# A change to a kernel

A Trainium2 kernel in raw Bass for eight cores. Each change is traced through the code before it is run; then its result is given, and at the end why.

## The inputs

From the reference program:

~~~python
D_MODEL = 1024
BATCH = 2
SEQ = 8192
DEPTH = 2
DEC_BATCH = 128
DEC_SEQ = 8
PAST_LEN = 16384
N_A_LAYERS = DEPTH // 2
N_B_LAYERS = DEPTH - N_A_LAYERS
HEAD_DIM = 64
N_HEADS = D_MODEL // HEAD_DIM
N_KV_HEADS = N_HEADS // 4
GROUP = N_HEADS // N_KV_HEADS
WINDOW = 128
Q_BLOCK = 128
ROPE_THETA = 500000.0
ROT_DIM = HEAD_DIM // 4
CONV_WIDTH = 3
D_FF = 2816
N_SUB = 3
EPS = 1e-6
NEG = -1e30
def setup_inputs(seed: int = 0) -> dict:
    key = jax.random.key(seed)
    ks = jax.random.split(key, 26)
    f32 = jnp.float32
    D = D_MODEL
    w_buf = min(WINDOW, PAST_LEN)
    def nrm(k, shape, scale):
        return jax.random.normal(k, shape, f32) * scale
    return {
        'x_prompt': nrm(ks[0], (BATCH, SEQ, D), 1.0),
        'x_sample': nrm(ks[1], (DEC_BATCH, DEC_SEQ, D), 1.0),
        'state_conv': nrm(ks[2], (N_A_LAYERS, DEC_BATCH, CONV_WIDTH - 1, D), 1.0),
        'cache_k_win': nrm(ks[3], (DEC_BATCH, w_buf, N_KV_HEADS, HEAD_DIM), 1.0),
        'cache_v_win': nrm(ks[4], (DEC_BATCH, w_buf, N_KV_HEADS, HEAD_DIM), 1.0),
        'c_prompt': nrm(ks[5], (BATCH, D), 1.0),
        'c_sample': nrm(ks[6], (DEC_BATCH, D), 1.0),
        'norm_g': 1.0 + nrm(ks[7], (DEPTH, N_SUB, D), 0.02),
        'w_ada': nrm(ks[8], (DEPTH, D, 3 * N_SUB * D), 0.5 * D ** -0.5),
        'b_ada': nrm(ks[9], (DEPTH, 3 * N_SUB * D), 0.02),
        'w_ffn_gate': nrm(ks[10], (DEPTH, 2, D, D_FF), D ** -0.5),
        'w_ffn_up': nrm(ks[11], (DEPTH, 2, D, D_FF), D ** -0.5),
        'w_ffn_down': nrm(ks[12], (DEPTH, 2, D_FF, D), D_FF ** -0.5),
        'conv_w_in': nrm(ks[13], (N_A_LAYERS, D, 3 * D), D ** -0.5),
        'conv_w': nrm(ks[14], (N_A_LAYERS, CONV_WIDTH, D), CONV_WIDTH ** -0.5),
        'conv_w_out': nrm(ks[15], (N_A_LAYERS, D, D), D ** -0.5),
        'kv_norm_g': 1.0 + nrm(ks[16], (D,), 0.02),
        'w_ada_kv': nrm(ks[17], (D, 2 * D), 0.5 * D ** -0.5),
        'b_ada_kv': nrm(ks[18], (2 * D,), 0.02),
        'w_k': nrm(ks[19], (D, N_KV_HEADS * HEAD_DIM), D ** -0.5),
        'w_v': nrm(ks[20], (D, N_KV_HEADS * HEAD_DIM), D ** -0.5),
        'attn_w_q': nrm(ks[21], (N_B_LAYERS, D, N_HEADS * HEAD_DIM), D ** -0.5),
        'attn_sinks': nrm(ks[22], (N_B_LAYERS, N_HEADS), 1.0),
        'attn_w_o': nrm(ks[23], (N_B_LAYERS, N_HEADS * HEAD_DIM, D), (N_HEADS * HEAD_DIM) ** -0.5),
        'final_norm_g': 1.0 + nrm(ks[24], (D,), 0.02),
    }
~~~

## The kernel

This version passes the check below. Parts that the changes do not touch are left out, as marked.

~~~python
import numpy as np
from contextlib import ExitStack
import concourse.bass as bass
import concourse.mybir as mybir
from concourse.bass_utils import run_bass_kernel_spmd
F32 = mybir.dt.float32
BF16 = mybir.dt.bfloat16
AF = mybir.ActivationFunctionType
ALU = mybir.AluOpType
D = 1024
DFF = 2816
NCORE = 8
T = 2306
SLOT = 12288
EPS = 1e-6
NEG = -1e30
NG0, KVG, FNG, BADA, CW, FLAG, SINK, SINKS, NSINK, NSINKS, NV = 0, 48, 56, 64, 224, 248, 249, 265, 269, 285, 269
MCOLS = 880
MUSED = 760
class Tile:
    def __init__(self, ti, c0, n, samp):
        self.ti, self.c0, self.n, self.samp = ti, c0, n, samp
        self.p0, self.pn = c0 + samp, n - samp
T0 = [Tile(0, 0, 258, 128)] + [Tile(1 + k, 258 + 512 * k, 512, 0) for k in range(4)]
T1 = [Tile(0, 0, 128, 128)] + T0[1:]
EARLY = [0, 1, 2, 3, 4]
LATE = [1, 2, 3, 4, 0]
TABLES = (54, 55)
SUBS = [(0, 0), (0, 1), (0, 2), "kv", (1, 0), (1, 1), (1, 2)]
MODSLOT = {(0, 0): 0, (0, 1): 1, (0, 2): 2, "kv": 0, (1, 0): 1, (1, 1): 2, (1, 2): 0, "final": 0}
BANKS = {"G": (0, 1), "U": (2, 3), "D": (4, 5, 6), "N": (7,), "S": (1, 2, 3, 4), "P": (0,)}
class Unit:
    def __init__(self, kind, t=None, i=0, part=None, norm=None, k=0):
        self.kind, self.t, self.i, self.part, self.norm, self.k = kind, t, i, part, norm, k
class Norm:
    def __init__(self, sub, no):
        self.sub, self.no, self.ab = sub, no, no % 2
def weave(lead, trail):
    out, n = [], len(lead)
    for a, u in enumerate(lead):
        out.append(u)
        out += trail[len(trail) * a // n:len(trail) * (a + 1) // n]
    return out
def make_order():
    parts, order = [], []
    later = {}
    clock = [0]
    ada_units = []
    def part(kind, **kw):
        p = dict(kind=kind, load=len(parts), **kw)
        parts.append(p)
        return p
    def ffn(layer, w, sizes, tiles, orders):
        f0 = 0
        out = []
        for F, o in zip(sizes, orders):
            out.append(part("ffn", layer=layer, which=w, f0=f0, F=F, tiles=[tiles[x] for x in o]))
            f0 += F
        return out
# ... lines 60 to 66 left out
    ao = part("attno", tiles=[T1[x] for x in LATE])
    f11 = ffn(1, 1, (4, 4, 2, 4, 4, 4), T1, [[1, 2, 0, 3, 4]] + [LATE] * 5)
    norms = {s: Norm(s, n) for n, s in enumerate(SUBS + ["final"])}
# ... lines 70 to 77 left out
    queue = []
    def squares(nm, t):
        out = []
        for j in range(8):
            out.append(Unit("sq", t, j, norm=nm))
            out[-1].pool = nm.sub not in ((1, 2), "final") and (nm.sub != (0, 0) or t.ti > 1)
            if j:
                out.append(Unit("nm", t, j - 1, norm=nm))
        return out + [Unit("nm", t, 7, norm=nm)]
    def to_h(nm, t):
        if nm.sub == "final":
            return [Unit("rs", t, norm=nm)], [Unit("yo", t, j, norm=nm) for j in range(8)]
        out = [Unit("hh", t, j, norm=nm) for j in range(8)] if t.pn else []
        return [Unit("rs", t, norm=nm)], out + ([Unit("hs", t, norm=nm)] if t.samp else [])
    def at(step, early, late):
        e, l = later.setdefault(step, ([], []))
        e += early
        l += late
    def adas(n):
        out = []
        for _ in range(min(n, len(queue))):
            u = queue.pop(0)
            out.append(u)
            if u.k + 2 < n_ada and u.k not in TABLES:
                out.append(Unit("aload", k=u.k + 2))
            if u.i == len(ada_of[u.norm.sub]) - 1 and u.norm.no:
                out.append(Unit("md", norm=u.norm))
        return out
    def emit(main, n_adas=0):
        early, late = later.pop(clock[0], ([], []))
        side = early + late + adas(n_adas)
        clock[0] += 1
        if not main:
            order.extend(side)
            return
        order.extend(weave(main, side))
    prev = []
    def normal(parts_, make, nxt, ada_rate, lag=2):
        nonlocal prev
        for pi, p in enumerate(parts_):
            for ti, t in enumerate(p["tiles"]):
                lead, trail = make(p, t)
                main = weave(lead, prev)
                if p["kind"] == "ffn" and p["layer"] == 1 and p["which"] == 0 and p["f0"] == 4 and ti == 2:
                    main.insert(0, Unit("mload"))
                if ti == 1 and 1 <= p["load"] and p["load"] + 1 < len(parts):
                    main.insert(len(main) // 2, Unit("load", part=parts[p["load"] + 1]))
                prev = trail
                if pi == len(parts_) - 1 and nxt:
                    hand_on(nxt, t, lag)
                emit(main, ada_rate(clock[0]))
    def hand_on(nxt, t, lag=2):
        tt = T1[t.ti] if nxt == "final" or (nxt != "kv" and nxt[0] == 1) else t
        at(clock[0] + lag, [], squares(norms[nxt], tt))
        a, b = to_h(norms[nxt], tt)
        at(clock[0] + lag + 1, a, b)
    def ffn_step(p, t):
        return [Unit("gu", t, f, p) for f in range(p["F"])], [Unit("dn", t, i, p) for i in range(8)]
    def conv_step(p, t):
        return [Unit("cina", t, 0, p), Unit("cinb", t, 0, p), Unit("cina", t, 1, p), Unit("cinb", t, 1, p)], [Unit("co", t, i, p) for i in range(8)]
    order.append(Unit("load", part=f00[0]))
    g = [ffn_step(f00[0], t) for t in T0]
    S = [squares(norms[0, 0], t) for t in T0]
    RH = [to_h(norms[0, 0], t) for t in T0]
    order.extend(S[0] + RH[0][0])
    order.extend(ada_of[0, 0][:8] + [Unit("aload", k=8), Unit("aload", k=9), Unit("md", norm=norms[0, 0])])
    order.extend(RH[0][1] + S[1] + RH[1][0])
    queue += ada_of[0, 0][8:] + ada_of[0, 1]
    order.extend(weave(g[0][0], RH[1][1]))
    order.extend(weave(g[1][0], S[2]) + [Unit("load", part=f00[1])] + adas(4))
    order.extend(weave(g[0][1], RH[2][0] + RH[2][1]))
    order.extend(weave(weave(g[2][0], g[1][1]), S[3] + RH[3][0] + RH[3][1]))
    order.extend(weave(weave(g[3][0], g[2][1]), S[4] + RH[4][0] + RH[4][1]))
    order.extend(weave(g[4][0], g[3][1]))
    prev = g[4][1]
    normal(f00[1:], ffn_step, (0, 1), lambda c: 1 if c % 2 == 0 else 0)
    queue += ada_of[0, 2]
    normal(cv, conv_step, (0, 2), lambda c: 1 if len(queue) else 0)
    order.append(Unit("cso"))
    queue += ada_of["kv"] + ada_of[1, 0]
    normal(f01[:-1], ffn_step, None, lambda c: 1 if len(queue) else 0)
    L = [ffn_step(f01[-1], T0[x]) for x in LATE]
    K = [[Unit("kk", T0[x], c, kv) for c in range(2)] + [Unit("vv", T0[x], b, kv) for b in range(4 if x else 2)] for x in LATE]
    F = [ffn_step(f10[0], T1[x]) for x in LATE]
    SS = [squares(norms["kv"], T0[x]) for x in LATE]
    RH = [to_h(norms["kv"], T0[x]) for x in LATE]
    H1 = [to_h(norms[1, 0], T1[x])[1] for x in LATE]
    order.extend(weave(L[0][0], prev))
    order.extend(weave(L[1][0], L[0][1] + [Unit("load", part=f10[0])]))
    order.extend(weave(weave(L[2][0], L[1][1]), SS[0] + RH[0][0]))
    order.extend(weave(weave(L[3][0], L[2][1]), RH[0][1] + SS[1]))
    order.extend(weave(K[0] + L[3][1], RH[1][0] + RH[1][1]))
    order.extend(weave(L[4][0], H1[0] + SS[2]))
    order.extend(weave(K[1] + weave(F[0][0], L[4][1]), RH[2][0] + RH[2][1] + H1[1]))
    order.extend(weave(K[2] + weave(F[1][0], F[0][1]), SS[3] + RH[3][0] + RH[3][1] + H1[2]))
    order.extend(weave(K[3] + weave(F[2][0], F[1][1]), SS[4] + RH[4][0] + RH[4][1] + H1[3]))
    order.extend(weave(K[4] + weave(F[3][0], F[2][1]), H1[4] + [Unit("load", part=f10[1])] + [Unit("aload", k=k + 2) for k in TABLES]))
    order.extend(weave(F[4][0], F[3][1]))
    prev = F[4][1]
    queue += ada_of[1, 1] + ada_of[1, 2]
    normal(f10[1:], ffn_step, (1, 1), lambda c: 1 if len(queue) else 0)
    def q_units(t, kcs):
        return [Unit("qq", t, 4 * kc + j, aq) for kc in kcs for j in range(4)]
    q0 = q_units(T1[1], (0,))
    emit(weave(q0, prev), 12)
    order.append(Unit("load", part=ao))
    prev = []
    stream = []
    def att(s):
        out = []
        for lag, stage in ((0, 0), (1, 1), (3, 2), (4, 3)):
            if 0 <= s - lag < len(stream):
                out.append(stream[s - lag][stage])
        return out
    phases = [(T1[1], 0), (T1[1], 1), (T1[2], 0), (T1[2], 1), (T1[0], 0), (T1[3], 1), (T1[3], 0), (T1[4], 1), (T1[4], 0)]
    for t, kc in phases:
        for k in range(4 if t.ti == 0 else 8):
            stream.append([Unit(x, t, k, part=ao, k=len(stream)) for x in ("as", "ar", "at", "av")])
            for u in stream[-1]:
                u.kc = kc
    own_q = {0: (1,), 2: (1,), 5: (0,), 7: (0,)}
    next_q = {1: (T1[2], (0,)), 3: (T1[0], (0, 1)), 4: (T1[3], (1,)), 6: (T1[4], (1,))}
    o_proj = {2: T1[1], 4: T1[2], 5: T1[0], 7: T1[3]}
    s = 0
    for pi, (t, kc) in enumerate(phases):
        n = 4 if t.ti == 0 else 8
        fill = {k: [] for k in range(n)}
        if pi in own_q:
            for k, u in enumerate(q_units(t, own_q[pi])):
                fill[k // 2].append(u)
        if pi in next_q:
            qs = q_units(*next_q[pi])
            for k, u in enumerate(qs):
                fill[k * n // len(qs)].append(u)
        if pi in o_proj:
            for k in range(8):
                fill[3 + k * (n - 3) // 8].append(Unit("oo", o_proj[pi], k, ao))
            hand_on((1, 2), o_proj[pi], 1)
        if pi == 7:
            fill[3].append(Unit("load", part=f11[0]))
        main = []
        for k in range(n):
            main += att(s) + fill[k]
            s += 1
        emit(main)
    for _ in range(4):
        order.extend(att(s))
        s += 1
    prev = [Unit("oo", T1[4], k, ao) for k in range(8)]
    hand_on((1, 2), T1[4], 1)
    normal(f11, ffn_step, "final", lambda c: 0)
    emit(prev)
    for _ in range(3):
        emit([])
    return order, parts, ada_of
def bank_use(u):
    if u.kind == "gu":
        return {"G": 1, "U": 1}
    if u.kind == "cina":
        return {"G": 1, "U": 2}
    if u.kind in ("dn", "co", "oo", "ada", "kk", "vv", "qq"):
        return {"D": 1}
    if u.kind == "as":
        return {"S": 2}
    if u.kind == "at":
        return {"P": 1}
    if u.kind == "av":
        return {"D": 1 if u.t.samp or u.i % 2 == 1 else 0}
    return {}
def build():
    nc = bass.Bass("TRN2", target_bir_lowering=False, dynamic_dma_scratch_size=4096)
    es = ExitStack()
    with es:
        def sem(name):
            return es.enter_context(nc.semaphore(name))
        def din(name, shape):
            return nc.dram_tensor(name, shape, F32, kind="ExternalInput").ap()
        def dout(name, shape):
            return nc.dram_tensor(name, shape, F32, kind="ExternalOutput").ap()
        xin = din("xin", [128, 8, T])
        cin = din("cin", [128, 8, 17])
# ... lines 259 to 283 left out
        def sb(name, shape, dt):
            return es.enter_context(nc.sbuf_tensor(name, shape, dt))
        X = sb("X", [128, 8, T], F32)
        Hb = sb("Hb", [128, 8, T], BF16)
        RING = [sb("ring%d" % i, [128, SLOT], BF16) for i in range(2)]
        ADAR = [sb("adar%d" % i, [128, 2048], BF16) for i in range(2)]
        MODALL = sb("MODALL", [128, 3, 24, 17], F32)
        MODS = [MODALL[:, i, :, :] for i in range(3)]
        MASKS = MODALL[:, :, :, :].rearrange("p s c b -> p (s c b)").bitcast(BF16)[:, 816:816 + MCOLS]
        SC = sb("SC", [128, 8, 17], BF16)
        Ab = [sb("Ab%d" % i, [128, 8, 17], F32) for i in range(2)]
        Gb = sb("Gb", [128, 8, 17], F32)
        VEC = sb("VEC", [128, NV + 20], F32)
        IDB = sb("IDB", [128, 128], BF16)
        ONES = sb("ONES", [128, 128], BF16)
        AB = [sb("ab%d" % i, [128, 4, 512], BF16) for i in range(2)]
        SG = [sb("sg%d" % i, [128, 512], F32) for i in range(2)]
        TMPA = sb("TMPA", [128, 1536], F32)
        TMP = [TMPA[:, 512 * i:512 * i + 512] for i in range(3)]
        RST = sb("RST", [128, 128], F32)
        SQ = [sb("sq%d" % i, [128, 512], BF16) for i in range(2)]
        STAT = sb("STAT", [128, 4, 6, 4], F32)
        PR = [sb("pr%d" % i, [128, 1024], BF16) for i in range(2)]
        KV = sb("KV", [128, 9220], BF16)
        RS = [sb("rs%d" % i, [128, 512], F32) for i in range(2)] + [PR[1][:, :].bitcast(F32)]
        KT = KV[:, 0:2 * T].rearrange("p (c t) -> p c t", c=2)
        V = KV[:, 2 * T:2 * T + 4608].rearrange("p (b d) -> p b d", b=18)
        KVF = KV[:, :].bitcast(F32)
        UB = [[KVF[:, (2 * jl + s) * 516:(2 * jl + s + 1) * 516] for s in range(2)] for jl in range(2)]
        CVB = [KVF[:, 2064 + 512 * i:2576 + 512 * i] for i in range(2)]
        SCS = KVF[:, 3088:3344].rearrange("p (j c) -> p j c", j=8)
        CSOS = KVF[:, 3344:3600].rearrange("p (j c) -> p j c", j=8)
        CSOP = KVF[:, 3600:3616].rearrange("p (j c) -> p j c", j=8)
        ZB = [PR[i][:, :].rearrange("p (c n) -> p c n", c=2) for i in range(2)]
        KO = PR[0][:, 0:512].bitcast(F32).rearrange("p (c n) -> p c n", c=2)
        VO = PR[0][:, 512:1024].bitcast(F32)
        PB = [ADAR[i // 2][:, i % 2 * 1024:i % 2 * 1024 + 1024].rearrange("p (i t k) -> p i t k", i=4, t=2) for i in range(4)]
        XB = X[:, :, :].rearrange("p a b -> p (a b)").bitcast(BF16).rearrange("p (a b) -> p a b", a=8)
        PT = [PR[i][:, :].rearrange("p (i q) -> p i q", i=8) for i in range(2)] + [XB[:, :, 256 + 128 * i:384 + 128 * i] for i in range(2)]
        QT = [AB[i] for i in range(2)]
        QZ = AB[0][:, :, :].rearrange("p a b -> p (a b)").rearrange("p (c b e j q) -> p c b e j q", c=2, b=16, e=2, j=4)
        bk = [es.enter_context(nc.psum_tensor("bk%d" % i, [128, 512], F32)) for i in range(8)]
        def bank(cls, n):
            return bk[d_bank[n] if cls == "D" else BANKS[cls][n % len(BANKS[cls])]]
        g_full, g_read = sem("g_full"), sem("g_read")
        u_full, u_read = sem("u_full"), sem("u_read")
        d_full, d_read = sem("d_full"), sem("d_read")
# ... lines 331 to 348 left out
        order, parts, ada_of = make_order()
        def s3(ap):
            return ap.rearrange("p (b i) -> p b i", b=16)
        def bc8(ap16):
            return ap16.unsqueeze(2).broadcast_to([128, 16, 8])
        def slot(part):
            return RING[part["load"] % 2]
        def ffn_w(part):
            s, n = slot(part), part["F"] * 128
            return (s[:, 0:8 * n].rearrange("p (k f) -> p k f", k=8), s[:, 8 * n:16 * n].rearrange("p (k f) -> p k f", k=8),
                    s[:, 16 * n:24 * n].rearrange("p (f d) -> p f d", f=part["F"]))
        def conv_w(part):
            s = slot(part)
            return [s[:, q * 2048:(q + 1) * 2048].rearrange("p (k f) -> p k f", k=8) for q in range(3)] + [s[:, 6144:8192].rearrange("p (c d) -> p c d", c=2)]
        def kv_w(part):
            s = slot(part)
            return s[:, 6144:8192].rearrange("p (k d) -> p k d", k=8), s[:, 8192:10240].rearrange("p (k d) -> p k d", k=8)
        def attn_w(part):
            s = slot(part)
            w = s[:, 0:8192].rearrange("p (k d) -> p k d", k=8)
            if part["kind"] == "attnq":
                return w, s[:, 8192:12288].rearrange("p (c b k) -> p c b k", c=2, b=16)
            return w, s[:, 8192:12288].rearrange("p (b d) -> p b d", b=16)
        def loads(part):
            s, kind = slot(part), part["kind"]
            if kind == "ffn":
                n = part["F"] * 3072
                src = wffn_d[part["layer"]][part["which"]][part["f0"] * 128 * 3072:(part["f0"] + part["F"]) * 128 * 3072].rearrange("(p f) -> p f", p=128)
                both = [(s[:, 6144:10240], wkv_d)] if "with_kv" in part else []
                return [(s[:, a * n // 3:(a + 1) * n // 3], src[:, a * n // 3:(a + 1) * n // 3]) for a in range(3)] + both
            if kind == "conv":
                return [(s[:, a:a + 4096], wconv_d[part["p"]][:, a:a + 4096]) for a in (0, 4096)]
            w, c = (wq_d, kct_d) if kind == "attnq" else (wo_d, vct_d)
            return [(s[:, 0:4096], w[:, 0:4096]), (s[:, 4096:8192], w[:, 4096:8192]), (s[:, 8192:12288], c)]
        ring_at, filled = {}, [0, 0]
        for p in parts:
            filled[p["load"] % 2] += 16 * len(loads(p))
            ring_at[p["load"]] = filled[p["load"] % 2]
        def ada_w(k):
            s = RING[1][:, k * 2048:(k + 1) * 2048] if k < 6 else ADAR[k % 2][:, :]
            return s.rearrange("p (k f) -> p k f", k=8)
        def rope_tab(u):
            return ADAR[u.tbl % 2][:, :].bitcast(F32).rearrange("p (a b) -> p a b", a=2)
        at = {"G": 0, "U": 0, "D": 0, "S": 0, "P": 0}
        n_ab = n_sg = n_h = n_hs = n_xs = n_tmp = n_sq = n_rs = n_k = n_q = n_kr = n_tap = n_y = n_hh = 0
        ab_of, ab_end, ab_uend = {}, {}, {}
        tmp_free, sg_free, rs_of, rs_free, sums_no = {}, {}, {}, {}, {}
        h_now, h_read, x_now, ada_d = {}, {}, {}, {}
        z_end, z_no = {}, {}
        sq_of, n_sq_by = {}, [0, 0]
        ab_md, mod_md = {}, {}
        qt_u = {0: 0, 1: 0}
        kv_tbl, q_tbl = {}, {}
        pt_free = {}
        part_end = {}
        d_bank, d_prev, d_last = {}, {}, {}
        first_s = [n for n, u in enumerate(order) if u.kind == "as"][0]
        last_oo = [n for n, u in enumerate(order) if u.kind == "oo"][-1]
        for t in T0:
            for j in range(8):
                x_now[t.ti, j] = (x_in[t.ti], 16)
        for place, u in enumerate(order):
            u.G, u.U, u.D, u.S, u.P = at["G"], at["U"], at["D"], at["S"], at["P"]
            for c, n in bank_use(u).items():
                at[c] += n
                if c == "D" and n:
                    b = BANKS["D"][1 + u.D % 2] if first_s <= place <= last_oo else BANKS["D"][u.D % 3]
                    d_bank[u.D], d_prev[u.D] = b, d_last.get(b)
                    d_last[b] = u.D
                if c == "S" and u.S == 0:
                    s4_free = d_last[BANKS["S"][3]] + 1
            ti = u.t.ti if u.t else None
            if u.part:
                part_end[u.part["load"]] = (at["U"], at["D"])
            if u.kind in ("gu", "cina", "kk", "vv", "qq"):
                u.h = dict(h_now[ti])
                h_read[ti] = (u_full, u.U + 1) if u.kind == "gu" else ((u_full, u.U + 2) if u.kind == "cina" else (d_full, u.D + 1))
            if u.kind == "gu":
                if u.i == 0:
                    ab_of[u.part["load"], ti] = n_ab
                    n_ab += 1
                u.ab = ab_of[u.part["load"], ti]
                ab_uend[u.ab] = u.U + 1
                u.abfree = ab_end.get(u.ab - 2, 0)
# ... lines 433 to 436 left out
            if u.kind == "dn":
                u.ab = ab_of[u.part["load"], ti]
                ab_end[u.ab] = u.D + 1
            if u.kind == "cina":
                if u.i == 0:
                    z_no[u.part["load"], ti] = len(z_no)
                u.z = z_no[u.part["load"], ti]
                if ti:
                    n_tap += 1
                u.tap = n_tap
                u_b = u.U + 1
            if u.kind == "cinb":
                u.U, u.z, u.tap = u_b - 1, z_no[u.part["load"], ti], n_tap
                ab_uend["z", u.z] = u.U + 2
                u.zfree = z_end.get(u.z - 2, 0)
            if u.kind == "co":
                u.z = z_no[u.part["load"], ti]
                z_end[u.z] = u.D + 1
            if u.kind in ("dn", "co", "oo"):
                u.xs_before = n_xs
                if u.t.samp:
                    n_xs += 1
                    u.xs = n_xs
                    x_now[ti, u.i] = (xs_done, n_xs)
                else:
                    x_now[ti, u.i] = (d_read, u.D + 1)
            if u.kind == "oo":
                h_read[ti] = (d_full, u.D + 1)
            if u.kind == "sq":
                if u.i == 0:
                    sums_no[u.norm.no, ti] = n_sq // 8
# ... lines 468 to 472 left out
            if u.kind == "nm":
                u.N = sums_no[u.norm.no, ti]
                u.no = 8 * u.N + u.i
            if u.kind == "rs":
                u.no = n_rs
                n_rs += 1
                if u.norm.sub == "kv":
                    u.rs = [1, 2, 3, 4, 0].index(ti) % 3
                else:
                    u.rs = n_rs % 2
                rs_of[u.norm.sub, ti] = (u.rs, u.no)
                u.free = rs_free.get(u.rs)
            if u.kind in ("hh", "hs", "yo"):
                u.rs, u.rsno = rs_of["kv" if u.norm.sub == (1, 0) else u.norm.sub, ti]
            if u.kind in ("hh", "hs"):
                u.hfree = h_read.get(ti)
                if u.kind == "hh":
# ... lines 490 to 492 left out
                    n_h += 1
                    rs_free[u.rs] = (tmp_full, n_hh)
                    tmp_free[u.tmp] = (h_done, n_h)
                else:
# ... lines 497 to 502 left out
                    u.no = n_hs
                    rs_free[u.rs] = tmp_free[u.tmp] = tmp_free[u.tmp + 1] = (hs_done, n_hs)
                h_now[ti] = {h_done: n_h if u.t.pn else 0, hs_done: n_hs if u.t.samp else 0}
                ab_md[u.norm.ab] = mod_md[MODSLOT[u.norm.sub]] = (n_h, n_hs)
                if u.norm.sub == (1, 0):
                    at_h = (n_h, n_hs)
            if u.kind == "yo":
                n_y += 1
                u.no = n_y
                rs_free[u.rs] = (y_full, n_y)
            if u.kind == "md":
                u.abfree = ab_md.get(u.norm.ab)
            if u.kind == "ada":
                ada_d[u.k] = u.D + 1
                u.modfree = mod_md.get(MODSLOT[u.norm.sub])
            if u.kind in ("kk", "qq"):
                u.tmp = n_tmp
                n_tmp += 2
                if u.kind == "kk":
                    n_k += 1
                    u.no = n_k
                else:
                    n_q += 1
                    u.no = n_q
                for x in range(2):
                    tmp_free[u.tmp + x] = (k_done, n_k) if u.kind == "kk" else (q_done, n_q)
            if u.kind == "kk" and u.i == 0:
                kv_tbl[ti] = len(kv_tbl)
            if u.kind == "kk":
                u.tbl = kv_tbl[ti]
            if u.kind == "qq":
                if ti not in q_tbl:
                    q_tbl[ti] = (len(q_tbl), n_q)
                u.tbl, u.tbl_q = q_tbl[ti]
                u.qfree = qt_u[u.i // 4 if ti else 0]
            if u.kind == "as":
                qt_u[u.kc if ti else 0] = u.S + 2
            if u.kind == "av":
                pt_free[u.k] = u.dend = u.D + 1
        sample_u = [u.S + 2 for u in order if u.kind == "as" and u.t.samp][-1]
        before_s = [(u.G, u.U) for u in order if u.kind == "as"][0]
        at_gate = [u.D + 1 for u in order if u.kind == "dn" and u.part["layer"] == 1 and u.part["which"] == 0][0]
        qn, q_seen = {}, 0
        for u in order:
            if u.kind == "qq":
                q_seen += 1
                qn[u.t.ti, u.i // 4] = q_seen
        ot_full = {}
        for u in order:
            if u.kind == "av":
                ot_full[u.t.ti] = u.dend
        s_last = [u.S + 2 for u in order if u.kind == "as"][-1]
        kk_last = [u for u in order if u.kind == "kk"][-1]
        qq_last = [u for u in order if u.kind == "qq"][-1]
        ada_last = [u.D + 1 for u in order if u.kind == "ada"][-1]
        sg_before_q = [u.U + 1 for u in order if u.kind == "gu" and u.part["layer"] == 1 and u.part["which"] == 0][-1]
        at_ab = [u.ab for u in order if u.kind == "dn" and u.part["layer"] == 1 and u.part["which"] == 0][-1]
        block = es.enter_context(nc.Block())
        @block.tensor
        def _(e):
            def take_g(n):
                if n >= 2:
                    e.wait_ge(g_read, n - 1)
                return bank("G", n)
            def take_u(n):
                if n >= 2:
                    e.wait_ge(u_read, n - 1)
                return bank("U", n)
            def take_d(n):
                if d_prev[n] is not None:
                    e.wait_ge(d_read, d_prev[n] + 1)
                return bank("D", n)
            def take_s(n):
                if n < 4:
                    e.wait_ge(u_read, before_s[1])
                    e.wait_ge(g_read, before_s[0])
                    e.wait_ge(d_read, s4_free)
                else:
                    e.wait_ge(s_read, n - 3)
                return bank("S", n)
            def mm8(out, w, mv):
                for kk in range(8):
                    ins = e.matmul(out, w(kk), mv(kk), start=kk == 0, stop=kk == 7)
                return ins
            def wait_h(u):
                for s, v in u.h.items():
                    if v:
                        e.wait_ge(s, v)
            def wait_ring(p):
                e.wait_ge(ring_in[p["load"] % 2], ring_at[p["load"]])
            e.wait_ge(ones_set, 1)
            started = set()
            for u in order:
                kind, t = u.kind, u.t
                if kind in ("gu", "cina", "kk", "qq") and u.part["load"] not in started:
                    started.add(u.part["load"])
                    wait_ring(u.part)
                if kind == "gu":
                    Wg, Wu, _ = ffn_w(u.part)
                    if u.i == 0:
                        wait_h(u)
                        if u.part["layer"] == 1 and u.part["which"] == 1 and u.part["f0"] == 0:
                            e.wait_ge(s_read, s_last)
                            e.wait_ge(pt_read, s_last // 2)
                    b = take_g(u.G)
                    mm8(b[:, :t.n], lambda kk: Wg[:, kk, u.i * 128:(u.i + 1) * 128], lambda kk: Hb[:, kk, t.c0:t.c0 + t.n]).then_inc(g_full, 1)
# ... lines 609 to 646 left out
                elif kind == "nm":
                    if u.i == 0 and u.N >= 1:
                        e.wait_ge(n_read, u.N)
                    e.wait_ge(*sq_of[u.no])
                    e.matmul(bank("N", 0)[:, :t.n], ONES[:, :], SQ[u.no % 2][:, :t.n], start=u.i == 0, stop=u.i == 7).then_inc(sq_used, 1)
                elif kind == "kk":
                    Wk, _ = kv_w(u.part)
                    if u.i == 0:
                        wait_h(u)
                    b = take_d(u.D)
                    mm8(b[:, :t.n], lambda kk: Wk[:, kk, u.i * 128:(u.i + 1) * 128], lambda kk: Hb[:, kk, t.c0:t.c0 + t.n]).then_inc(d_full, 1)
                elif kind == "vv":
                    Wv = kv_w(u.part)[1]
                    c0 = t.c0 + 128 * u.i if t.ti else (0, 130)[u.i]
                    b = take_d(u.D)
                    mm8(b[:, 0:256], lambda kk: Hb[:, kk, c0:c0 + 128], lambda kk: Wv[:, kk, :]).then_inc(d_full, 1)
                elif kind == "qq":
                    Wq, _ = attn_w(u.part)
                    wait_h(u)
                    b = take_d(u.D)
                    mm8(b[:, :t.n], lambda kk: Wq[:, kk, u.i * 128:(u.i + 1) * 128], lambda kk: Hb[:, kk, t.c0:t.c0 + t.n]).then_inc(d_full, 1)
                elif kind == "as":
                    bs = [take_s(u.S), take_s(u.S + 1)]
                    if u.k == 0:
                        e.wait_ge(k_done, kk_last.no)
                        e.wait_ge(masks_in, 16)
                        e.wait_ge(idb_in, 16)
                    if t.samp:
                        KC = attn_w(parts[u.part["load"] - 1])[1]
                        e.wait_ge(q_done, qn[t.ti, 1])
                        for i in range(4):
                            bb, b_ = bs[i // 2][:, (i % 2) * 256:(i % 2) * 256 + 256], 4 * u.i + i
                            m = MASKS[:, 384:384 + 2 * (248 - 8 * b_)].rearrange("p (t k) -> p t k", t=2)[:, :, 0:128]
                            e.matmul(bb.rearrange("p (t k) -> p t k", t=2), IDB[:, :], m, start=i % 2 == 0, stop=False)
                            for kc in range(2):
                                qz = QZ[:, kc, b_, :, :, :].rearrange("p e j q -> p (e j q)")
                                e.matmul(bb[kc * 64:(kc + 1) * 64, 0:128], qz, KC[:, kc, b_, :], start=False, stop=False)
                                ins = e.matmul(bb[kc * 64:(kc + 1) * 64, 128:256], qz, KT[:, kc, 0:128], start=False, stop=i % 2 == 1)
                            if i % 2 == 1:
                                ins.then_inc(s_full, 1)
                    else:
                        e.wait_ge(q_done, qn[t.ti, u.kc])
                        blk, jj = u.i // 2, u.i % 2
                        k0 = t.c0 + 128 * blk - 128
                        if t.ti == 1 and blk == 0:
                            m = MASKS[:, 0:512].rearrange("p (t k) -> p t k", t=2)[:, :, 0:128]
                        else:
                            m = MASKS[:, 128:384].rearrange("p (t k) -> p t k", t=2)
                        for e_ in range(2):
                            e.matmul(bs[e_][:, :].rearrange("p (j t k) -> p j t k", j=2, t=2), IDB[:, :], m.unsqueeze(1).broadcast_to([128, 2, 2, 128]), start=True, stop=False)
                        for x in range(4):
                            j2, e_ = x // 2, x % 2
                            ins = e.matmul(bs[e_][:, j2 * 256:(j2 + 1) * 256], QT[u.kc][e_ * 64:(e_ + 1) * 64, 2 * jj + j2, 128 * blk:128 * blk + 128],
                                           KT[e_ * 64:(e_ + 1) * 64, u.kc, k0:k0 + 256], start=False, stop=j2 == 1)
                            if j2 == 1:
                                ins.then_inc(s_full, 1)
                elif kind == "at":
                    e.wait_ge(p_done, u.k + 1)
                    if u.k:
# ... lines 706 to 711 left out
                elif kind == "av":
                    if not t.samp and u.i % 2 == 0:
                        continue
                    e.wait_ge(pt_read, u.k + 1)
                    if t.samp:
# ... lines 717 to 719 left out
                        VC = attn_w(u.part)[1]
                        for i in range(4):
                            for kc in range(2):
                                for e_ in range(2):
                                    g = 2 * kc + e_
                                    r = slice(kc * 64 + e_ * 32, kc * 64 + e_ * 32 + 32)
                                    o = b[e_ * 64:(e_ + 1) * 64, i * 64 + kc * 32:i * 64 + kc * 32 + 32]
                                    pt = PT[u.k % 4].rearrange("p (t i) q -> p t i q", t=2)
                                    e.matmul(o, VC[:, 4 * u.i + i, g * 64:(g + 1) * 64], pt[:, 0, i, r], start=True, stop=False)
                                    ins = e.matmul(o, V[:, 0, g * 64:(g + 1) * 64], pt[:, 1, i, r], start=False, stop=True)
                        ins.then_inc(d_full, 1)
                    else:
# ... lines 732 to 749 left out
        def _(e):
# ... lines 751 to 753 left out
            for u in order:
# ... lines 755 to 776 left out
                elif kind == "rs":
                    e.wait_ge(sq_used, 8 * (u.no + 1))
                    if u.free:
                        e.wait_ge(*u.free)
                    e.activation(out=RS[u.rs][:, :t.n], in_=bank("N", 0)[:, :t.n], func=AF.Ln, bias=EPS, scale=1.0 / D).then_inc(n_read, 1)
                    e.wait_ge(n_read, u.no + 1)
                    e.activation(out=RS[u.rs][:, :t.n], in_=RS[u.rs][:, :t.n], func=AF.Exp, scale=-0.5).then_inc(rs_full, 1)
                elif kind == "hh":
                    e.wait_ge(tmp_full, u.tmp_no + 1)
                    if u.hfree:
                        e.wait_ge(*u.hfree)
                    e.activation(out=Hb[:, u.i, t.p0:t.p0 + t.pn], in_=TMP[u.tmp % 3][:, :t.pn], func=AF.Identity,
                                 bias=MODS[MODSLOT[u.norm.sub]][:, u.i, 0:1], scale=Ab[u.norm.ab][:, u.i, 0:1]).then_inc(h_done, 1)
                elif kind == "as":
                    e.wait_ge(max_done, u.k + 1)
                    if u.k == 0:
# ... lines 793 to 802 left out
                    e.activation(out=st[:, 4, :], in_=st[:, 2, :], func=AF.Exp).then_inc(exp_done, 1)
                elif kind == "at":
                    e.wait_ge(pt_full, u.k + 1)
                    if u.k == 0:
# ... lines 807 to 811 left out
        def _(e):
            st = 0
            def settle():
                e.wait_ge(dve_step, st)
            def tmp_ready(n):
                if n >= 3:
                    e.wait_ge(*tmp_free[n - 3])
            def resid(u, gp, gs):
# ... lines 820 to 822 left out
                b = bank("D", u.D)
                if not t.samp:
                    e.scalar_tensor_tensor(out=xs, in0=b[:, :t.n], scalar=gp, in1=xs, op0=ALU.mult, op1=ALU.add).then_inc(d_read, 1)
                    return
                if u.xs > 1:
                    e.wait_ge(xs_done, u.xs - 1)
                ins = e.tensor_tensor(out=s3(RST[:, :]), in0=s3(b[:, 0:128]), in1=bc8(gs), op=ALU.mult)
                if t.pn:
                    ins.then_inc(dve_step, 1)
                    nonlocal st
                    st += 1
                    e.scalar_tensor_tensor(out=X[:, u.i, t.p0:t.p0 + t.pn], in0=b[:, 128:t.n], scalar=gp, in1=X[:, u.i, t.p0:t.p0 + t.pn], op0=ALU.mult, op1=ALU.add).then_inc(d_read, 1)
                    settle()
                else:
                    ins.then_inc(d_read, 1)
                    e.wait_ge(d_read, u.D + 1)
                e.tensor_tensor(out=X[:, u.i, 0:128], in0=X[:, u.i, 0:128], in1=RST[:, :], op=ALU.add).then_inc(xs_done, 1)
            e.memset(ONES[:, :], 1.0).then_inc(ones_set, 1)
            e.wait_ge(vec_in, 16)
            e.tensor_scalar(out=VEC[:, NSINK:NSINK + 20], in0=VEC[:, SINK:SINK + 20], scalar1=-1.0, scalar2=None, op0=ALU.mult).then_inc(dve_step, 1)
            st += 1
            settle()
            gb_set = 0
            for u in order:
                kind, t = u.kind, u.t
                if kind == "ada":
                    ms = MODS[MODSLOT[u.norm.sub]]
                    b0 = BADA + 2 * u.k
                    e.wait_ge(d_full, u.D + 1)
                    if u.i == 0 and u.modfree:
                        e.wait_ge(h_done, u.modfree[0])
                        e.wait_ge(hs_done, u.modfree[1])
                    e.tensor_tensor(out=ms[:, 2 * u.i:2 * u.i + 2, :], in0=bank("D", u.D)[:, 0:34].rearrange("p (c s) -> p c s", c=2),
                                    in1=VEC[:, b0:b0 + 2].unsqueeze(2).broadcast_to([128, 2, 17]), op=ALU.add).then_inc(d_read, 1)
                elif kind == "md":
                    n, ms = u.norm, MODS[MODSLOT[u.norm.sub]]
                    if n.sub == "kv":
                        ng = VEC[:, KVG:KVG + 8]
                    else:
                        ng = VEC[:, NG0 + (n.sub[0] * 3 + n.sub[1]) * 8:NG0 + (n.sub[0] * 3 + n.sub[1]) * 8 + 8]
                    if u.abfree:
                        e.wait_ge(h_done, u.abfree[0])
# ... lines 865 to 872 left out
                elif kind == "hh":
                    e.wait_ge(rs_full, u.rsno + 1)
                    tmp_ready(u.tmp)
                    w = TMP[u.tmp % 3]
                    e.tensor_tensor(out=w[:, :t.pn], in0=X[:, u.i, t.p0:t.p0 + t.pn], in1=RS[u.rs][:, t.samp:t.n], op=ALU.mult).then_inc(tmp_full, 1)
                elif kind == "hs":
                    e.wait_ge(rs_full, u.rsno + 1)
# ... lines 880 to 884 left out
                    hb = Hb[:, :, 0:128].rearrange("p j (b i) -> p j b i", b=16)
                    e.tensor_tensor(out=w, in0=X[:, :, 0:128], in1=RS[u.rs][:, 0:128].unsqueeze(1).broadcast_to([128, 8, 128]), op=ALU.mult).then_inc(dve_step, 1)
                    st += 1
                    settle()
# ... lines 889 to 894 left out
                elif kind == "yo":
                    e.wait_ge(rs_full, u.rsno + 1)
                    xs = X[:, u.i, t.c0:t.c0 + t.n]
                    e.scalar_tensor_tensor(out=xs, in0=xs, scalar=VEC[:, FNG + u.i:FNG + u.i + 1], in1=RS[u.rs][:, :t.n], op0=ALU.mult, op1=ALU.mult).then_inc(y_full, 1)
                elif kind == "gu":
                    if u.i == 0:
                        e.wait_ge(d_full, u.abfree)
                        if u.part["which"] == 1 and u.part["layer"] == 1:
                            e.wait_ge(s_full, s_last)
                    e.wait_ge(u_full, u.U + 1)
                    e.wait_ge(g_read, u.G + 1)
                    e.tensor_tensor(out=AB[u.ab % 2][:, u.i, :t.n], in0=SG[u.sg % 2][:, :t.n], in1=bank("U", u.U)[:, :t.n], op=ALU.mult).then_inc(u_read, 1)
# ... lines 907 to 989 left out
                    e.tensor_tensor(out=zb[:, u.i, :t.n], in0=cv[:, :t.n], in1=bank("U", u.U + 1)[:, :t.n], op=ALU.mult).then_inc(u_read, 1)
# ... lines 991 to 1024 left out
                        e.tensor_reduce(out=sk[:, 0, 2 * x:2 * x + 2], in_=bank("S", u.S + x)[:, :].rearrange("p (i k) -> p i k", i=2), axis=mybir.AxisListType.X, op=ALU.max, negate=True).then_inc(dve_step, 1)
# ... lines 1026 to 1039 left out
                elif kind == "av":
# ... lines 1041 to 1044 left out
                    elif u.i % 2 == 1:
                        e.wait_ge(d_full, u.dend)
                        c0 = t.c0 + 128 * (u.i // 2)
                        e.tensor_copy(out=Hb[:, 4 * u.kc:4 * u.kc + 4, c0:c0 + 128], in_=bank("D", u.D)[:, :].rearrange("p (c q) -> p c q", c=4)).then_inc(d_read, 1)
        @block.gpsimd
        def _(e):
            def load(p):
                for (o, i) in loads(p):
                    e.dma_start(out=o, in_=i).then_inc(ring_in[p["load"] % 2], 16)
            for k in range(8):
                e.dma_start(out=ada_w(k), in_=wada_d[k].rearrange("p (k f) -> p k f", k=8)).then_inc(head_in[k] if k < 6 else ada_in[k % 2], 16)
            n_rot = 0
            for u in order:
                kind, t = u.kind, u.t
                if kind == "load":
# ... lines 1060 to 1062 left out
                    elif k >= 2:
                        e.wait_ge(u_full, part_end[k - 2][0])
                        e.wait_ge(d_full, part_end[k - 2][1])
                        if parts[k - 2]["kind"] == "attnq":
                            e.wait_ge(s_full, sample_u)
                    load(u.part)
                    if k == 1:
# ... lines 1070 to 1133 left out
            def x_load(t):
                e.dma_start(out=X[:, :, t.c0:t.c0 + t.n], in_=xin[:, :, t.c0:t.c0 + t.n]).then_inc(x_in[t.ti], 16)
# ... lines 1136 to 1186 left out
_NC = [None]
def _rope_tables(pos):
# ... lines 1189 to 1193 left out
    C = np.ones((64, n), np.float32)
    S = np.zeros((64, n), np.float32)
# ... lines 1196 to 1200 left out
def kernel(x_prompt, x_sample, state_conv, cache_k_win, cache_v_win, c_prompt, c_sample,
# ... lines 1202 to 1210 left out
    def fm(v):
        v = f(v)
        lead = v.shape[:-1]
        return np.moveaxis(v.reshape(lead + (8, 128)), -1, 0)
    def rows(w):
        return f(w).reshape(-1, 128, w.shape[-1]).transpose(1, 0, 2)
    def flat(a):
        return np.ascontiguousarray(a).reshape(128, -1)
# ... lines 1219 to 1229 left out
    for kc in range(2):
# ... lines 1231 to 1264 left out
    for c in range(NCORE):
# ... lines 1266 to 1274 left out
        pos = np.concatenate([np.tile(16384 + np.arange(8), 16), np.arange(s0 - 130, s0 + 2048)]).astype(np.int64)
# ... lines 1276 to 1282 left out
        m.update(xin=np.ascontiguousarray(xin.reshape(T, 8, 128).transpose(2, 1, 0)),
                 cin=np.ascontiguousarray(cin.reshape(17, 8, 128).transpose(2, 1, 0)),
                 scin=np.ascontiguousarray(scin.reshape(32, 8, 128).transpose(2, 1, 0)),
                 kcache=np.ascontiguousarray(kc_.reshape(16, 128, 256)), vcache=np.ascontiguousarray(vc_.reshape(16, 128, 256)),
                 kct=flat(kc_.reshape(16, 128, 2, 2, 64).transpose(3, 4, 2, 0, 1)),
                 vct=flat(vc_.reshape(16, 128, 256).transpose(1, 0, 2)),
# ... lines 1289 to 1292 left out
    R = res.results
    def tokens(a):
        return a.transpose(2, 1, 0).reshape(a.shape[2], -1)
# ... lines 1296 to 1305 left out
    return tuple(np.ascontiguousarray(o.astype(np.float32)) for o in outs)
~~~

## The check

Each version is built for the chip and then run in the instruction-level simulator with its race detector on. The run must end, and the outputs must be finite and agree with the reference within bounds. A version can fail by a data race, a semaphore race, a deadlock, NaN or inf, wrong values, a read of memory that it has not written, or a refusal by the build. The simulator fills memory that was never written with NaN and refuses most reads of bytes that still belong to an earlier tile.

## Change 1, to the kernel above

~~~diff
--- before.py
+++ after.py
@@ -183,46 +183,44 @@
     order.append(Unit("load", part=ao))
     prev = []
     stream = []
-    def att(s):
-        out = []
-        for lag, stage in ((0, 0), (1, 1), (3, 2), (4, 3)):
-            if 0 <= s - lag < len(stream):
-                out.append(stream[s - lag][stage])
-        return out
     phases = [(T1[1], 0), (T1[1], 1), (T1[2], 0), (T1[2], 1), (T1[0], 0), (T1[3], 1), (T1[3], 0), (T1[4], 1), (T1[4], 0)]
     for t, kc in phases:
         for k in range(4 if t.ti == 0 else 8):
-            stream.append([Unit(x, t, k, part=ao, k=len(stream)) for x in ("as", "ar", "at", "av")])
+            stream.append([Unit(x, t, k, part=ao, k=len(stream)) for x in ("ss", "as", "ar", "at", "av")])
             for u in stream[-1]:
                 u.kc = kc
-    own_q = {0: (1,), 2: (1,), 5: (0,), 7: (0,)}
-    next_q = {1: (T1[2], (0,)), 3: (T1[0], (0, 1)), 4: (T1[3], (1,)), 6: (T1[4], (1,))}
-    o_proj = {2: T1[1], 4: T1[2], 5: T1[0], 7: T1[3]}
-    s = 0
-    for pi, (t, kc) in enumerate(phases):
-        n = 4 if t.ti == 0 else 8
-        fill = {k: [] for k in range(n)}
-        if pi in own_q:
-            for k, u in enumerate(q_units(t, own_q[pi])):
-                fill[k // 2].append(u)
-        if pi in next_q:
-            qs = q_units(*next_q[pi])
-            for k, u in enumerate(qs):
-                fill[k * n // len(qs)].append(u)
-        if pi in o_proj:
-            for k in range(8):
-                fill[3 + k * (n - 3) // 8].append(Unit("oo", o_proj[pi], k, ao))
-            hand_on((1, 2), o_proj[pi], 1)
-        if pi == 7:
-            fill[3].append(Unit("load", part=f11[0]))
-        main = []
-        for k in range(n):
-            main += att(s) + fill[k]
-            s += 1
-        emit(main)
-    for _ in range(4):
-        order.extend(att(s))
-        s += 1
+    def att(s):
+        return [stream[s - lag][stage] for lag, stage in ((-1, 0), (0, 1), (1, 2), (3, 3), (4, 4)) if 0 <= s - lag < len(stream)]
+    fill = {s: [] for s in range(len(stream) + 4)}
+    def put(units, places):
+        for u, s in zip(units, places):
+            fill[s].append(u)
+    rest = []
+    for step in sorted(later):
+        early, late = later.pop(step)
+        rest += early + late
+    put(rest, [k * 16 // len(rest) for k in range(len(rest))])
+    put(q_units(T1[1], (1,)), (0, 1, 3, 4))
+    put(q_units(T1[2], (0,)), (7, 9, 11, 13))
+    put(q_units(T1[2], (1,)), (15, 16, 17, 19))
+    put(q_units(T1[0], (0, 1)), (23, 23, 25, 25, 27, 27, 29, 29))
+    put(q_units(T1[3], (1,)), (31, 32, 32, 33))
+    put(q_units(T1[3], (0,)), (35, 36, 37, 39))
+    put(q_units(T1[4], (1,)), (43, 45, 47, 49))
+    put(q_units(T1[4], (0,)), (51, 52, 53, 55))
+    put([Unit("oo", T1[1], k, ao) for k in range(8)], (20, 22, 24, 26, 28, 30, 34, 34))
+    put([Unit("oo", T1[2], k, ao) for k in range(8)], (36, 38, 40, 42, 44, 46, 48, 50))
+    put([Unit("oo", T1[0], k, ao) for k in range(8)], (52, 52, 52, 52, 54, 54, 54, 54))
+    put([Unit("oo", T1[3], k, ao) for k in range(8)], (56, 58, 59, 60, 61, 62, 63, 64))
+    fill[59].append(Unit("load", part=f11[0]))
+    for x, sq_at, h_at in ((1, 36, 44), (2, 52, 60), (0, 60, 64), (3, 66, 71)):
+        sq, (rs, h) = squares(norms[1, 2], T1[x]), to_h(norms[1, 2], T1[x])
+        w = {1: 8, 2: 8, 0: 4, 3: 5}[x]
+        put(sq, [sq_at + k * w // 16 for k in range(16)])
+        put(rs + h, [h_at + (k * 8 // 9 if x in (1, 2) else 0) for k in range(9)])
+    order.append(stream[0][0])
+    for s in range(len(stream) + 4):
+        order.extend(att(s) + fill[s])
     prev = [Unit("oo", T1[4], k, ao) for k in range(8)]
     hand_on((1, 2), T1[4], 1)
     normal(f11, ffn_step, "final", lambda c: 0)
@@ -230,6 +228,19 @@
     for _ in range(3):
         emit([])
     return order, parts, ada_of
+def behind_maxima(order):
+    out, held, on = [], [], False
+    last = [n for n, u in enumerate(order) if u.kind == "as"][-1]
+    for n, u in enumerate(order):
+        on = u.kind == "ss" or on and n < last
+        if on and u.kind in ("qq", "oo"):
+            held.append(u)
+            continue
+        out.append(u)
+        if u.kind == "as":
+            out += held
+            held = []
+    return out
 def bank_use(u):
     if u.kind == "gu":
         return {"G": 1, "U": 1}
@@ -237,7 +248,7 @@
         return {"G": 1, "U": 2}
     if u.kind in ("dn", "co", "oo", "ada", "kk", "vv", "qq"):
         return {"D": 1}
-    if u.kind == "as":
+    if u.kind == "ss":
         return {"S": 2}
     if u.kind == "at":
         return {"P": 1}
@@ -400,9 +411,9 @@
         qt_u = {0: 0, 1: 0}
         kv_tbl, q_tbl = {}, {}
         pt_free = {}
-        part_end = {}
+        part_end, s_of = {}, {}
         d_bank, d_prev, d_last = {}, {}, {}
-        first_s = [n for n, u in enumerate(order) if u.kind == "as"][0]
+        first_s = [n for n, u in enumerate(order) if u.kind == "ss"][0]
         last_oo = [n for n, u in enumerate(order) if u.kind == "oo"][-1]
         for t in T0:
             for j in range(8):
@@ -535,12 +546,15 @@
                     q_tbl[ti] = (len(q_tbl), n_q)
                 u.tbl, u.tbl_q = q_tbl[ti]
                 u.qfree = qt_u[u.i // 4 if ti else 0]
+            if u.kind == "ss":
+                s_of[u.k] = u.S
+                qt_u[u.kc if ti else 0] = u.S + 2
             if u.kind == "as":
-                qt_u[u.kc if ti else 0] = u.S + 2
+                u.S = s_of[u.k]
             if u.kind == "av":
                 pt_free[u.k] = u.dend = u.D + 1
-        sample_u = [u.S + 2 for u in order if u.kind == "as" and u.t.samp][-1]
-        before_s = [(u.G, u.U) for u in order if u.kind == "as"][0]
+        sample_u = [u.S + 2 for u in order if u.kind == "ss" and u.t.samp][-1]
+        before_s = [(u.G, u.U) for u in order if u.kind == "ss"][0]
         at_gate = [u.D + 1 for u in order if u.kind == "dn" and u.part["layer"] == 1 and u.part["which"] == 0][0]
         qn, q_seen = {}, 0
         for u in order:
@@ -551,7 +565,7 @@
         for u in order:
             if u.kind == "av":
                 ot_full[u.t.ti] = u.dend
-        s_last = [u.S + 2 for u in order if u.kind == "as"][-1]
+        s_last = [u.S + 2 for u in order if u.kind == "ss"][-1]
         kk_last = [u for u in order if u.kind == "kk"][-1]
         qq_last = [u for u in order if u.kind == "qq"][-1]
         ada_last = [u.D + 1 for u in order if u.kind == "ada"][-1]
@@ -665,7 +679,7 @@
                     wait_h(u)
                     b = take_d(u.D)
                     mm8(b[:, :t.n], lambda kk: Wq[:, kk, u.i * 128:(u.i + 1) * 128], lambda kk: Hb[:, kk, t.c0:t.c0 + t.n]).then_inc(d_full, 1)
-                elif kind == "as":
+                elif kind == "ss":
                     bs = [take_s(u.S), take_s(u.S + 1)]
                     if u.k == 0:
                         e.wait_ge(k_done, kk_last.no)
@@ -843,7 +857,7 @@
             st += 1
             settle()
             gb_set = 0
-            for u in order:
+            for u in behind_maxima(order):
                 kind, t = u.kind, u.t
                 if kind == "ada":
                     ms = MODS[MODSLOT[u.norm.sub]]
~~~

### Trace

1. The diff, in order.
 - `make_order`: each attention item gains a first unit `ss`; `att(s)` now emits ss(s+1), as(s), ar(s-1), at(s-3), av(s-4). Phase loops become explicit step lists in `fill`; leftover `later` entries become `rest`.
 - `behind_maxima`: new order for the vector queue only; `qq`/`oo` move behind the next `as`. It touches d_read and TMP order.
 - `bank_use`: the S banks (1 to 4) are counted at `ss`.
 - Bookkeeping: `first_s`, `before_s`, `sample_u`, `s_last` and `qt_u` come from `ss`; `as` takes its S number from `s_of`.
 - Tensor queue: score matmuls run at `ss`. The vector loop iterates `behind_maxima(order)`.

2. Stream length: eight phases of 8 and one of 4 give 68 items (0..67), with steps 0..71. `fill` has 72 entries and the largest place is 71. Phase bases: T1[1] 0 and 8, T1[2] 16 and 24, T1[0] 32, T1[3] 36 (kc 1) and 44 (kc 0), T1[4] 52 and 60.

3. Does `as` still read its own banks? ss(k) takes 2k and 2k+1; by as(k), `at["S"]` is 2k+4 in the middle of the stream, but `u.S = s_of[u.k]` restores 2k. For ss(2), n=4, `e.wait_ge(s_read, n - 3)` asks for 1, a read of item 0. For ss(67), n=134 asks for 131, a read of item 65. Item k-2 never depends on ss(k), so no cycle forms. The first four banks wait on `before_s` and `s4_free`, both computed at the first `ss`, where D also moves to banks 5 and 6. The range of D's two-bank regime starts at that same unit.

4. Is d_read order kept? It is a count, so vector drains must follow D numbers. A `qq`/`oo` in fill[s] comes after av(s-4), and is released straight after as(s+1), before av(s-3). No `av` is crossed, and held units keep their order. At the last `as` (step 67), `n < last` is false and `held` is flushed, so fill[66] is flushed and later steps are unheld. `d_prev + 1` waits stay exact.

5. Can the tensor queue wait on a held drain that needs the tensor queue? fill[52] is the heaviest: one `qq` and four `oo`, with two D banks. The third D waits for the `qq` drain, which follows as(53) on the vector engine. as(53) needs ss(53), issued in att(52), ahead of fill[52]. The drains then proceed alternately with the matmuls. fill[54], with four `oo`, is released by as(55), whose ss(55) is in att(54). That closes for units whose only dependency is the maxima.

6. Non-held vector units could sit in front of a held one while depending on a matmul behind it. `hh` needs `rs`, which needs `nm`. For T1[1], squares sit at 36..43 and `rs` plus hh0 at 44. nm7 is in fill[43] after that step's `qq`; that matmul needs at most oo42's bank, drained after as(43). The vector engine passes as(43) before hh0, so this is satisfied. For T1[2], nm7 in fill[59] follows oo59, needing oo58, drained after as(59); hh0 is in fill[60]. hs of T1[0] at 64 needs nm7 at 63, behind oo63, under the same rule.

7. What about `sq` itself? fill[54] holds oo4..7, nm1, sq3, and sq3 reuses the SQ buffer nm1 reads. If `sq` with pool false ran on the vector engine, sq3 would stand ahead of held drains which nm1 needs. Its lines are left out. If it runs on ScalarE, sq3 waits for nm1, nm1 for the drains, and the drains for as(55) on VectorE, which needs ss(55) and already issued work; no cycle. The printed vector branches show no `sq`, but 907 to 989 are hidden, so this remains a residual risk, not a finding.

8. TMP numbering is shared by `qq` (two slots) and `hh` (one), and `tmp_ready(n)` waits on n-3. Does the moved order close a loop? In `rest`, the 27 units are rs(T4), eight `hh`, sixteen sq/nm, rs(T0), hs. At k*16//27: fill[0] is rs, hh0 and then `qq`; fill[1] is hh1, hh2 and then `qq`; hs lands at 15. `rest` is put first, so `hh` precedes `qq`, and each held `qq` is released before the next fill. In fill[45] the order is `qq` (n, n+1) then hh1 (n+2). The vector engine runs hh1 first, waiting for tmp n-1, which is hh0 of fill[44]. The hh of fill[46], number n+3, waits for `q_done` of that `qq`, drained after as(46). A second `hh` in one such fill would have waited on the held `qq`; places 44,45,46,47,48,49,50,51 put one per step from 45 on, and fill[44] has no `qq`. The 60s have no `qq`, so step 64's several units are harmless. Slot padding for hs is hidden.

9. QT reuse: first overwrites against the last `ss` of the old contents.
 - T1[2] kc 0 at 7; ss(7) at step 6. kc 1 at 15; ss(15) at 14.
 - T1[0] at 23; ss(23) at 22. T1[3] kc 1 at 31; ss(31) at 30. kc 0 at 35; ss(35) at 34.
 - T1[4] at 43 and 51; ss(43) at 42, ss(51) at 50.
 `qfree` therefore names the right count every time. The opposite direction: ss(8) in att(7) needs T1[1] kc 1, last at 4; ss(16) in att(15), last at 13; ss(32) in att(31), last at 29; ss(36) in att(35), last at 33; ss(52) in att(51), last at 49. All drains come after as(last+1), already supplied.

10. Hb: `av` overwrites chunks that `qq` of the same tile reads. T1[1] kc 1 ends in fill[4]; the first writing `av` is item 1 at step 5. T1[2] ends at 19 against 21; T1[3] at 39 against 41; T1[4] at 55 against 57. The copy waits `d_full` for `u.dend`, which counts every earlier D matmul, and the Trainium skill's TensorE page states matmuls complete in program order. The hazard is ordered.

11. `oo` against its input: av(15) at 19, first `oo` 20; av(31) at 35, first 36; av(35) at 39, first 52; av(51) at 55, first 56. Squares follow the last drain: 34 to 36, 50 to 52, 54 to 60, 64 to 66. The sequences of `qq` tiles and `oo` tiles match the old ones, so table numbering is unchanged.

12. N bank: `rs` waits `sq_used` of 8*(no+1), and nm0 waits n_read of N. Order: T1[1] rs 44; T1[2] squares 52..59, rs 60; T1[0] squares from 60, put after that rs; rs 64; T1[3] squares 66..70, rs 71. Sums and rs numbers agree. RS alternates two buffers, with `rs_free` guarding T1[3] against T1[2]'s hh, ending at 67.

13. Clock: the stream no longer advances it; after `later` is emptied, T1[4]'s squares go one step ahead and its h two, while f11 reaches tile 4 at its fifth step. The f11 load at 59 comes after the last `qq` at 55 and also waits `sample_u`, so KC's ring is free. The first f11 gate still waits `s_read, s_last`, protecting bank 4.

14. Nothing printed fails. The riskiest new access is the delayed vector drain of a D bank; `take_d`'s `d_read, d_prev[n] + 1` closes it because no `av` is crossed. Residual doubt lies in the hidden placement of `sq` and slot padding, where a deadlock would come first. The forecast is a pass.

Verdict before the run: it passes the check (chance of passing: 84 in 100).

### Result

The version passed the check. It also gave the right result on a Trainium2 chip.

## Why change 1 passed

A near version failed with a data race:

~~~text
RaceCondition: Single-core race (core 0)
WRITE(Hb) without proper synchronization with prior op READ(Hb) which is PE instruction #11387, but this WRITE is only synchronized with PE instructions through #11386.
Prior Instruction I-13925 :  PE Matmult out=[dt.float32@bk6_set:[[512, 128], [1, 512]]] in=[dt.bfloat16@Hb_set+770:[[18448, 128], [1, 512]], dt.bfloat16@ring0_set+896:[[12288, 128], [1, 128]]] start_tensor_calc=True stop_tensor_calc=False tile_size=(128, 128) tile_position=(0, 0) 
Current Instruction I-28339 : DVE TensorCopy out=[dt.bfloat16@Hb_set+770:[[18448, 128], [2306, 4], [1, 128]]] in=[dt.float32@bk5_set:[[512, 128], [1, 512]]]  update:S[d_read]++1
~~~

From that version to this one:

~~~diff
--- before.py
+++ after.py
@@ -196,12 +196,17 @@
         for u, s in zip(units, places):
             fill[s].append(u)
+    rest = []
+    for step in sorted(later):
+        early, late = later.pop(step)
+        rest += early + late
+    put(rest, [k * 16 // len(rest) for k in range(len(rest))])
     put(q_units(T1[1], (1,)), (0, 1, 3, 4))
     put(q_units(T1[2], (0,)), (7, 9, 11, 13))
-    put(q_units(T1[2], (1,)), (15, 17, 19, 21))
+    put(q_units(T1[2], (1,)), (15, 16, 17, 19))
     put(q_units(T1[0], (0, 1)), (23, 23, 25, 25, 27, 27, 29, 29))
     put(q_units(T1[3], (1,)), (31, 32, 32, 33))
-    put(q_units(T1[3], (0,)), (35, 37, 39, 41))
+    put(q_units(T1[3], (0,)), (35, 36, 37, 39))
     put(q_units(T1[4], (1,)), (43, 45, 47, 49))
-    put(q_units(T1[4], (0,)), (51, 53, 55, 57))
+    put(q_units(T1[4], (0,)), (51, 52, 53, 55))
     put([Unit("oo", T1[1], k, ao) for k in range(8)], (20, 22, 24, 26, 28, 30, 34, 34))
     put([Unit("oo", T1[2], k, ao) for k in range(8)], (36, 38, 40, 42, 44, 46, 48, 50))
~~~

The place where the near version broke is `Hb`. A tile's q projections read it, and the `av` copies `out=Hb[:, 4 * u.kc:4 * u.kc + 4, c0:c0 + 128]` overwrite it in place.

The copy's printed protection is `e.wait_ge(d_full, u.dend)`. It covers D matmuls numbered up to that `av`, and no `qq` issued later. The Trainium skill's TensorE page says matmuls complete in program order, so every `qq` of the tile must stand ahead of its first writing `av`.

In this version T1[2]'s last `qq` is in `fill[19]`. Item 16 is even and writes nothing; item 17's `av` comes in att(21). T1[3] has 39 against 41, T1[4] 55 against 57.

The near version put T1[2]'s kc 1 projections at `(15, 17, 19, 21)`. Since `att(s) + fill[s]` puts `av` first, the `qq` with i=7 came behind item 17's `av`. The message names that pair: the read takes `Hb_set+770` (T1[2]'s c0, 258 + 512) with weights at `ring0_set+896`, which is 7*128, first kk; the write is the copy to `Hb_set+770`, ordered through #11386 but not #11387. Its 41 and 57 places had the same shape, though the message does not name them. The `rest` lines, also absent there, do not enter this message.

The trace in hindsight. Step 10 decided it: it set "T1[2] ends at 19 against 21", "T1[3] at 39 against 41" and "T1[4] at 55 against 57" against `u.dend` and the in-order matmuls. The near version's race is exactly this hazard. Step 14 ranked the delayed D-bank drain as riskiest; the near run points to the `Hb` overwrite instead. Step 7 and the slot padding named in step 8 rested on left-out lines; the passing run settles that they caused no deadlock in the simulator, and the chip run gave the right result.

To carry over. When projection units are re-spaced around a stage that overwrites their input in place, compare each tile's last reader with its first writer in issue order, and check that the writer's semaphore count includes that reader.
